# A change to a kernel

A Trainium2 kernel in Tile for eight cores. Each change is traced through the code before it is run; then its result is given, and at the end why.

## The inputs

From the reference program:

~~~python
D_MODEL = 1024
BATCH = 1
SEQ = 1024
DEPTH = 1
CHUNK = 64
HEAD_DIM = 64
N_HEADS_A = 8
N_HEADS_B = 8
WIDTH_A = N_HEADS_A * HEAD_DIM
WIDTH_B = N_HEADS_B * HEAD_DIM
LEFT_CHUNKS = 8
BAND = (LEFT_CHUNKS + 1) * CHUNK
REL_CLIP = 256
N_REL = 2 * REL_CLIP + 1
SB_BLOCK = 128
D_FF = -(-8 * D_MODEL // (3 * 256)) * 256
IN_COLS = 3 * WIDTH_A + 3 * WIDTH_B + 2 * D_MODEL
DEEPNORM_ALPHA = (2 * DEPTH) ** 0.25
DEEPNORM_BETA = (8 * DEPTH) ** -0.25
LN_EPS = 1e-5
kernel_name = "hybrid_chunk_relbias_stickbreaking_deepnorm"
_drawn_inputs = setup_float32
def setup_float32(seed: int = 0) -> dict:
    key = jax.random.key(0)
    ks = jax.random.split(key, 16)
    D = D_MODEL
    x = jax.random.normal(ks[0], (BATCH, SEQ, D), jnp.float32)
    w_in = jax.random.normal(ks[1], (DEPTH, D, IN_COLS), jnp.float32) * D ** -0.5
    col_scale = jnp.concatenate([
        jnp.ones((2 * WIDTH_A,)), jnp.full((WIDTH_A,), DEEPNORM_BETA),
        jnp.ones((2 * WIDTH_B,)), jnp.full((WIDTH_B,), DEEPNORM_BETA),
        jnp.ones((2 * D,))]).astype(jnp.float32)
    w_in = w_in * col_scale
    b_gate = 0.01 * jax.random.normal(ks[2], (DEPTH, 2 * D), jnp.float32)
    rel_bias = 0.1 * jax.random.normal(ks[3], (DEPTH, N_HEADS_A, N_REL), jnp.float32)
    w_proj_a = jax.random.normal(ks[4], (DEPTH, WIDTH_A, D), jnp.float32) * WIDTH_A ** -0.5
    w_proj_b = jax.random.normal(ks[5], (DEPTH, WIDTH_B, D), jnp.float32) * WIDTH_B ** -0.5
    w_out = jax.random.normal(ks[6], (DEPTH, D, D), jnp.float32) * (D ** -0.5 * DEEPNORM_BETA)
    ln1_g = 1.0 + 0.02 * jax.random.normal(ks[7], (DEPTH, D), jnp.float32)
    ln1_b = 0.02 * jax.random.normal(ks[8], (DEPTH, D), jnp.float32)
    w_ffn_in = jax.random.normal(ks[9], (DEPTH, D, 2 * D_FF), jnp.float32) * D ** -0.5
    w_ffn_out = jax.random.normal(ks[10], (DEPTH, D_FF, D), jnp.float32) * (D_FF ** -0.5 * DEEPNORM_BETA)
    ln2_g = 1.0 + 0.02 * jax.random.normal(ks[11], (DEPTH, D), jnp.float32)
    ln2_b = 0.02 * jax.random.normal(ks[12], (DEPTH, D), jnp.float32)
    return {"x": x, "w_in": w_in, "b_gate": b_gate, "rel_bias": rel_bias,
            "w_proj_a": w_proj_a, "w_proj_b": w_proj_b, "w_out": w_out,
            "ln1_g": ln1_g, "ln1_b": ln1_b, "w_ffn_in": w_ffn_in,
            "w_ffn_out": w_ffn_out, "ln2_g": ln2_g, "ln2_b": ln2_b}
def setup_float32(seed=0):
    import zlib
    import numpy as np
    out = dict(_drawn_inputs(seed))
    spreads = {}
    factors = {'b_gate': 64.0,
     'rel_bias': 8.0,
     'w_proj_a': 3.309,
     'ln1_g': 2.749,
     'ln1_b': 2.86,
     'ln2_g': 7.991,
     'ln2_b': 8.159}
    for name, (base, spread) in spreads.items():
        noise = np.random.default_rng([zlib.crc32(name.encode()), seed]).standard_normal(out[name].shape)
        drawn = base * np.exp(spread * noise) if base else spread * noise
        out[name] = __import__('jax').numpy.asarray(drawn.astype(out[name].dtype))
    for name, factor in factors.items():
        out[name] = (out[name] * factor).astype(out[name].dtype)
    return out
def setup_inputs():
    return {k: jnp.asarray(v).astype(jnp.bfloat16) for k, v in setup_float32(0).items()}
~~~

## The kernel

This version passes the check below.

~~~python
from concourse import mybir
import concourse.bass as bass
from concourse.libnrt import PhysicalAddress, get_dma_mask_from_physical, logical_to_physical_core_id
from concourse.kernels.custom_comms.operand import DstId, remote_transfer
NODE = 128
ALPHA = 2.0 ** 0.25
EPS = 1e-5
NEG = -1e30
DEPTH = 3
def input_shard_spec():
    return {"w_ffn_out": (None, "hbm", None)}
def plan(node):
    return [logical_to_physical_core_id(l, node, trn_type="TRN2") for l in range(NODE)]
def p2p(tc, cc, sem, sends_of, cap=16):
    for arm in tc.SwitchCoreId([mybir.EngineType.Pool], n=4 * NODE):
        phys = plan(arm.node_id_4 & 1)
        lg = arm.logical % NODE
        rank = lg % 8
        me = phys[lg]
        sends = sends_of(rank)
        taken = 0
        trs = []
        per = min(cap, 16 // max(1, len(sends)))
        for (d, s, o) in sends:
            pd = phys[lg - rank + d]
            free = get_dma_mask_from_physical(me, pd) & ~taken
            mine = [e for e in range(16) if free >> e & 1][:per]
            assert len(mine) == per, (hex(free), per)
            m = sum(1 << e for e in mine)
            taken |= m
            pa = PhysicalAddress.from_phys(pd)
            trs.append(remote_transfer(dst_ids=[DstId(rid=pa.rid, pnc=pa.pnc)], dma_engine_mask=m,
                                       remote_sem=sem.sem, src=s, dst=o))
        if trs:
            cc.remote_dma_fused(trs)
def kernel(tc, ins, outs):
    nc = tc.nc
    bf = mybir.dt.bfloat16
    f32 = mybir.dt.float32
    A = mybir.AluOpType
    F = mybir.ActivationFunctionType
    out = outs[0]
    G = [list(range(8))]
    x, w_in = ins["x"], ins["w_in"]
    pid = nc.partition_id()
    half = pid % 2
    import contextlib
    es = contextlib.ExitStack()
    with es:
        big = es.enter_context(tc.sbuf_pool(name="big", bufs=1))
        one = es.enter_context(tc.sbuf_pool(name="one", bufs=1))
        wk = es.enter_context(tc.sbuf_pool(name="wk", bufs=2))
        psp = es.enter_context(tc.psum_pool(name="psp", bufs=6))
        psb = es.enter_context(tc.psum_pool(name="psb", bufs=1))
        dram = es.enter_context(tc.tile_pool(name="dram", bufs=1, space=bass.MemoryType.DRAM))
        BT = dict(xs="b0", fi1="b0", xT="b1", fi2="b1", wg0="b2", fo0="b2", wg1="b3", fo1="b3", wp="b4", fin0="b4",
                  wo="b5", fin1="b5", fi0="b6")
        def btile(name):
            return big.tile([128, 8, 1024], bf, name=name, tag=BT[name])
        def ps(shape, dt=f32, name="ps"):
            t = psp.tile([128, 512 if dt == f32 else 1024], dt, name=name, tag="ps")
            if len(shape) == 2:
                return t[:, 0:shape[1]]
            return t[:, 0:shape[1] * shape[2]].rearrange("p (a b) -> p a b", a=shape[1])
        ident = one.tile([128, 128], bf, name="ident")
        nc.gpsimd.memset(ident[:], 1.0)
        nc.gpsimd.affine_select(out=ident[:], in_=ident[:], compare_op=A.is_equal, fill=0.0, base=0,
                                pattern=[[-1, 128]], channel_multiplier=1)
        tri = one.tile([128, 128], bf, name="tri")
        nc.gpsimd.memset(tri[:], -1.0)
        nc.gpsimd.affine_select(out=tri[:], in_=tri[:], compare_op=A.is_ge, fill=0.0, base=0,
                                pattern=[[-1, 128]], channel_multiplier=1)
        dmask = one.tile([128, 128], bf, name="dmask")
        nc.gpsimd.memset(dmask[:], NEG)
        nc.gpsimd.affine_select(out=dmask[:], in_=dmask[:], compare_op=A.is_ge, fill=0.0, base=0,
                                pattern=[[-1, 128]], channel_multiplier=1)
        nones = one.tile([128, 128], bf, name="nones")
        nc.gpsimd.memset(nones[:], -1.0)
        id64 = one.tile([128, 64], f32, name="id64")
        nc.vector.tensor_copy(id64[:], ident[:, 0:64])
        onesf = one.tile([128, 128], f32, name="onesf")
        nc.vector.memset(onesf[:], 1.0)
        avg = one.tile([128, 1], bf, name="avg")
        nc.vector.memset(avg[:], 1.0 / 1024)
        mhalf = one.tile([128, 1], f32, name="mhalf")
        nc.vector.memset(mhalf[:], -0.5)
        es.enter_context(tc.manual_schedule(engines={mybir.EngineType.PE, mybir.EngineType.Activation,
                                                     mybir.EngineType.DVE, mybir.EngineType.Pool}))
        hist = []
        def wdma(o, i):
            d = nc.sync.dma_start(out=o, in_=i)
            if len(hist) >= DEPTH:
                tc.add_manual_dep(d.ins, hist[-DEPTH].ins.name,
                                  mybir.DependencyInfo(mybir.DependencyClass.Sync, mybir.DependencyReason.DATA),
                                  reason="throttle")
            hist.append(d)
        warm = one.tile([128, 512], bf, name="warm", tag="h")
        nc.vector.memset(warm[:], 0.0)
        pwm = ps([128, 512], name="pwm")
        for _ in range(4):
            nc.tensor.matmul(pwm, warm[:, 0:128], warm[:], start=True, stop=True)
        xs = btile("xs")
        xT = btile("xT")
        nc.vector.memset(xT[:, :, 0:1], 0.0)
        rrow = one.tile([1, 768], bf, name="rrow", tag="snd")
        rtmp = one.tile([1, 513], bf, name="rtmp", tag="sp1_0")
        vec = one.tile([32, 128], bf, name="vec")
        wqkv = one.tile([128, 3, 8, 2, 64], bf, name="wqkv", tag="wqkv")
        hk = one.tile([128, 640], bf, name="hk")
        nc.scalar.dma_start(out=rtmp[:], in_=ins["rel_bias"][0, bass.ds(pid, 1), :])
        def ldx(b):
            nc.sync.dma_start(out=xs[:, b, :], in_=x[0, b * 128:(b + 1) * 128, :])
        def ldw(j):
            for ab in range(2):
                nc.sync.dma_start(out=wqkv[:, j, :, ab, :],
                                  in_=w_in[0, :, bass.ds(pid * 64 + (ab * 3 + j) * 512, 64)].rearrange("(k p) n -> p k n", p=128))
        ldx(0); ldx(1); ldw(0); ldx(2); ldx(3); ldw(1); ldx(4); ldx(5); ldw(2); ldx(6); ldx(7)
        qA = one.tile([128, 1024], bf, name="qA", tag="qA")
        qB = one.tile([128, 1024], bf, name="qB", tag="qB")
        kA = one.tile([128, 1024], bf, name="kA")
        kB = one.tile([128, 1024], bf, name="kB")
        RB = [one.tile([128, 512], bf, name=f"RB{i}") for i in range(7)]
        nc.vector.memset(qB[0:64, :], 0.0)
        nc.vector.memset(qA[64:128, :], 0.0)
        nc.vector.memset(kA[64:128, :], 0.0)
        nc.vector.memset(kB[0:64, :], -1.0)
        nc.vector.tensor_copy(rrow[:, 0:384], rtmp[:, 129:513])
        nc.vector.tensor_copy(rrow[:, 384:768], rtmp[:, 512:513].to_broadcast([1, 384]))
        src = rrow[:]
        nc.gpsimd.dma_start(out=vec[0:16, :], in_=ins["b_gate"][0, :].rearrange("(k p) -> k p", p=128))
        nc.gpsimd.dma_start(out=vec[16:24, :], in_=ins["ln1_g"][0, :].rearrange("(k p) -> k p", p=128))
        nc.gpsimd.dma_start(out=vec[24:32, :], in_=ins["ln1_b"][0, :].rearrange("(k p) -> k p", p=128))
        nc.gpsimd.dma_start(out=hk[:], in_=bass.AP(tensor=src.tensor, offset=src.offset, ap=[src.ap[0], [1, 128], [1, 640]]))
        nc.gpsimd.memset(hk[0:64, 0:64], NEG)
        nc.gpsimd.memset(hk[64:128, 576:640], NEG)
        wg = [btile("wg0"), btile("wg1")]
        for j in range(2):
            for k in range(8):
                wdma(wg[j][:, k:k + 1], w_in[0, k * 128:(k + 1) * 128, 3072 + j * 1024:4096 + j * 1024].rearrange("(k p) n -> p k n", p=128))
        wp = btile("wp")
        for j, n in enumerate(("w_proj_a", "w_proj_b")):
            for hh in range(0, 8, 2):
                wdma(wp[j * 64:(j + 1) * 64, hh:hh + 2], ins[n][0, hh * 64:hh * 64 + 128, :].rearrange("(h p) n -> p h n", p=64))
        wo = btile("wo")
        for k in range(8):
            wdma(wo[:, k:k + 1], ins["w_out"][0, k * 128:(k + 1) * 128, :].rearrange("(k p) n -> p k n", p=128))
        GRP = [4, 4, 3]
        fi = []
        fiT = []
        for gI in range(3):
            t = btile(f"fi{gI}")
            fiT.append(t)
            n = GRP[gI] * 128
            v = t[:].rearrange("p (t k) n -> p t (k n)", t=2).rearrange("p t (k n) -> p t k n", k=8)
            for tt in range(2):
                for k in range(0, 8, 2):
                    wdma(v[:, tt, k:k + 2, 0:n],
                         ins["w_ffn_in"][0, k * 128:k * 128 + 256, bass.ds(half * 1408 + (tt * 2816 + gI * 512), n)].rearrange("(k p) n -> p k n", p=128))
            fi.append(v)
        g2 = one.tile([128, 512], bf, name="g2")
        b2 = one.tile([128, 512], bf, name="b2")
        for t, n in ((g2, "ln2_g"), (b2, "ln2_b")):
            for j in range(2):
                wdma(t[j * 64:(j + 1) * 64, :], ins[n][0:1, j * 512:(j + 1) * 512].to_broadcast([64, 512]))
        fo = [btile("fo0"), btile("fo1")]
        def U_fo():
            mark = one.tile([1, 1], bf, name="mark")
            nc.gpsimd.tensor_copy(mark[:], wg[0][0:1, 0, 0:1])
            nc.gpsimd.tensor_copy(mark[:], wg[1][0:1, 0, 0:1])
            for k in range(11):
                wdma(fo[k // 8][:, k % 8:k % 8 + 1], ins["w_ffn_out"][0, k * 128:(k + 1) * 128, :].rearrange("(k p) n -> p k n", p=128))
        V = one.tile([128, 8, 128], bf, name="V")
        PIECES = [(0, 512), (512, 768), (768, 1024)]
        rcvs = {}
        dg = one.tile([128, 2, 64], f32, name="dg")
        nc.gpsimd.memset(dg[:], 0.0)
        x1s = [None, qA[:].rearrange("p (a k r) -> p a k r", a=2, k=8)]
        xrs = []
        for c in range(2):
            xr = one.tile([128, 8, 128], bf, name=f"xr{c}")
            nc.vector.memset(xr[:, :, 64:128], 0.0)
            xrs.append(xr)
        xo = one.tile([128, 8, 2, 64], bf, name="xo")
        ax = one.tile([128, 8, 2, 64], f32, name="ax")
        gt = one.tile([128, 16, 2, 64], bf, name="gt")
        vT = one.tile([128, 32], f32, name="vT")
        bgh = one.tile([128, 16], f32, name="bgh")
        g1x = one.tile([128, 8, 64], bf, name="g1x")
        b1x = one.tile([128, 8, 64], bf, name="b1x")
        def U_vec():
            pvec = ps([128, 32], bf, "pvec")
            nc.tensor.transpose(pvec[:], vec[:], ident[0:32, 0:32])
            nc.vector.tensor_copy(vT[:], pvec[:])
            nc.vector.tensor_scalar(bgh[:], vT[:, 0:16], 0.5, None, op0=A.mult)
            nc.gpsimd.tensor_copy(g1x[:], vT[:, 16:24].unsqueeze(2).to_broadcast([128, 8, 64]))
            nc.gpsimd.tensor_copy(b1x[:], vT[:, 24:32].unsqueeze(2).to_broadcast([128, 8, 64]))
        def U_x(b, act):
            pt = ps([128, 8, 128], bf, "xtp")
            for k in range(8):
                nc.tensor.transpose(pt[:, k, :], xs[:, b, k * 128:(k + 1) * 128], ident[:])
            if act is None:
                nc.vector.tensor_copy(xT[:, 0:5, b * 128:(b + 1) * 128], pt[:, 0:5])
                nc.scalar.copy(xT[:, 5:8, b * 128:(b + 1) * 128], pt[:, 5:8])
            else:
                (nc.scalar.copy if act else nc.vector.tensor_copy)(xT[:, :, b * 128:(b + 1) * 128], pt[:])
        pqs = {}
        def U_q(h, part=None):
            if part != 1:
                pqs[h] = ps([128, 512], name="pq")
            pq = pqs[h]
            w = slice(0, 512) if part is None else slice(part * 256, part * 256 + 256)
            for k in range(8):
                nc.tensor.matmul(pq[:, w], wqkv[:, 0, k].rearrange("p a n -> p (a n)"), xT[:, k, h * 512 + w.start:h * 512 + w.stop], start=k == 0, stop=k == 7)
            if part != 0:
                sl = slice(h * 512, (h + 1) * 512)
                nc.scalar.activation(qA[0:64, sl], pq[0:64], F.Copy, scale=0.125)
                nc.scalar.activation(qB[64:128, sl], pq[64:128], F.Copy, scale=0.125)
        def U_k(h):
            sl = slice(h * 512, (h + 1) * 512)
            pk = ps([128, 512], name="pk")
            for k in range(8):
                nc.tensor.matmul(pk[:], wqkv[:, 1, k].rearrange("p a n -> p (a n)"), xT[:, k, sl], start=k == 0, stop=k == 7)
            nc.vector.tensor_copy(kA[0:64, sl], pk[0:64])
            nc.scalar.copy(kB[64:128, sl], pk[64:128])
        pvs = {}
        def U_v(h, part, act):
            if part == 0:
                pvs[h] = ps([128, 4, 128], name="pv")
            pv = pvs[h]
            for b in range(part * 2, part * 2 + 2):
                for k in range(8):
                    r0 = (h * 4 + b) * 128
                    nc.tensor.matmul(pv[:, b, :], xT[:, k, r0:r0 + 128], wqkv[:, 2, k].rearrange("p a n -> p (a n)"), start=k == 0, stop=k == 7)
            if part == 1:
                (nc.scalar.copy if act else nc.vector.tensor_copy)(V[:, h * 4:(h + 1) * 4, :], pv[:])
        def U_own(c):
            nc.vector.tensor_copy(xo[:, :, c, :], xT[:, :, bass.ds(pid * 64 + c * 512, 64)])
            nc.vector.tensor_scalar(ax[:, :, c, :], xo[:, :, c, :], ALPHA, None, op0=A.mult)
        sp = {}
        def U_z(c, kb):
            q0, q1 = max(kb * 128, c * 512), c * 512 + 512
            pz = ps([128, 512], name="pz")[:, 0:q1 - q0]
            diag = kb * 128 >= c * 512
            nc.tensor.matmul(pz, kB[:, kb * 128:(kb + 1) * 128], qB[:, q0:q1], start=True, stop=not diag)
            if diag:
                nc.tensor.matmul(pz[:, 0:128], ident[:], dmask[:], start=False, stop=True)
            t = one.tile([128, q1 - q0], bf, name=f"sp{c}_{kb}", tag=f"sp{c}_{kb}")
            nc.scalar.activation(t[:], pz, F.Softplus)
            sp[c, kb] = t
        st_ = {}
        def U_As(b):
            k0 = max(0, b - 4)
            n = b + 1 - k0
            S = psb.tile([128, 1024], f32, name="S", tag="S")
            w0 = min(512, n * 128)
            nc.tensor.matmul(S[:, 0:w0], qA[:, b * 128:(b + 1) * 128], kA[:, k0 * 128:k0 * 128 + w0], start=True, stop=True)
            if n == 5:
                nc.tensor.matmul(S[:, 512:640], qA[:, b * 128:(b + 1) * 128], kA[:, k0 * 128 + 512:k0 * 128 + 640], start=True, stop=True)
            W = n * 128
            S2 = wk.tile([128, 640], f32, name="S2")
            mx = wk.tile([128, 1], f32, name="mx")
            nc.vector.tensor_tensor_reduce(S2[:, 0:W], S[:, 0:W], hk[:, 0:W][:, ::-1], 1.0, -3e38, A.add, A.max, mx[:])
            nmx = wk.tile([128, 1], f32, name="nmx")
            nc.vector.tensor_scalar(nmx[:], mx[:], -1.0, None, op0=A.mult)
            st_[b] = (k0, n, W, S2, nmx)
        def U_Ae(b):
            k0, n, W, S2, nmx = st_[b]
            P = wk.tile([128, 640], bf, name="P")
            sm = wk.tile([128, 1], f32, name="sm")
            nc.scalar.activation(P[:, 0:W], S2[:, 0:W], F.Exp, bias=nmx[:], accum_out=sm[:])
            st_[b] = (k0, n, W, P, sm)
        def U_An(b):
            k0, n, W, P, sm = st_[b]
            rs = wk.tile([128, 1], f32, name="rs")
            nc.vector.reciprocal(rs[:], sm[:])
            nc.vector.tensor_scalar(P[:, 0:W], P[:, 0:W], rs[:], None, op0=A.mult)
        def U_At(b):
            k0, n, W, P, sm = st_[b]
            pT = ps([128, 1024], bf, "pT")
            for j in range(n):
                nc.tensor.transpose(pT[:, j * 128:(j + 1) * 128], P[:, j * 128:(j + 1) * 128], ident[:])
            PT = wk.tile([128, 640], bf, name="PT")
            nc.vector.tensor_copy(PT[:, 0:W], pT[:, 0:W])
            st_[b] = (k0, n, PT)
        acc_ = {}
        OTs = {}
        def U_Ap(b):
            c = b // 4
            if b % 4 == 0:
                acc_["OA", c] = ps([128, 512], name="pOA")
                OTs[c] = wk.tile([128, 512], bf, name="OT")
            k0, n, PT = st_[b]
            o = (b % 4) * 128
            for j in range(n):
                nc.tensor.matmul(acc_["OA", c][:, o:o + 128], V[:, k0 + j, :], PT[:, j * 128:(j + 1) * 128], start=j == 0, stop=j == n - 1)
            if b % 4 == 3:
                nc.scalar.copy(OTs[c][0:64, :], acc_["OA", c][0:64])
        w_ = {}
        def U_B1(c, kb):
            top = 4 * c + 3
            q0, q1 = max(kb * 128, c * 512), c * 512 + 512
            diag = kb * 128 >= c * 512
            off = q0 - c * 512
            pw = ps([128, 512], name="pw")
            rhs = qB[:, q0:q1] if kb == top else acc_[c, kb][:, off:512]
            nc.tensor.matmul(pw[:, off:512], kB[:, kb * 128:(kb + 1) * 128], rhs, start=True, stop=False)
            if diag:
                nc.tensor.matmul(pw[:, off:off + 128], ident[:], dmask[:], start=False, stop=False)
            nc.tensor.matmul(pw[:, off:512], tri[:], sp[c, kb][:], start=False, stop=True)
            w = wk.tile([128, 512], bf, name="w")
            nc.scalar.activation(w[:, off:512], pw[:, off:512], F.Exp)
            w_[c, kb] = w
        def U_rb(c, ids):
            for i in ids:
                nc.vector.tensor_copy(RB[i][64:128, :], qB[64:128, c * 512:c * 512 + 512])
        sh = {}
        def U_sh(c, kb):
            s1 = sp[c, kb]
            t = wk.tile([64, 512], bf, name="sh")
            nc.gpsimd.tensor_copy(t[:, 0:s1.shape[1]], s1[64:128, :])
            sh[c, kb] = t
        def U_acc(c, kb):
            top = 4 * c + 3
            off = max(kb * 128, c * 512) - c * 512
            ao = max(0, (kb + 1) * 128 - c * 512)
            na = RB[(top - 1 - kb + 3 * c) % 7]
            s1 = sp[c, kb + 1]
            s2 = sh[c, kb + 1][:, 0:512 - ao]
            if kb == top - 1:
                nc.vector.tensor_tensor(na[0:64, ao:512], s2, s1[0:64, :], op=A.add)
            else:
                nc.vector.tensor_tensor(na[0:64, ao:512], acc_[c, kb + 1][0:64, ao:512], s1[0:64, :], op=A.add)
                nc.vector.tensor_tensor(na[0:64, ao:512], na[0:64, ao:512], s2, op=A.add)
            if ao > off:
                nc.gpsimd.memset(na[0:64, off:ao], 0.0)
            acc_[c, kb] = na
        def U_B2(c, kb):
            top = 4 * c + 3
            off = max(kb * 128, c * 512) - c * 512
            if kb == top:
                acc_["OB", c] = ps([128, 512], name="pOB")
            nc.tensor.matmul(acc_["OB", c][:, off:512], V[:, kb, :], w_[c, kb][:, off:512], start=kb == top, stop=kb == 0, skip_group_check=True)
        OTrs = {}
        def U_A2A(c):
            OT = OTs[c]
            (nc.scalar.copy if c else nc.vector.tensor_copy)(OT[64:128, :], acc_["OB", c][64:128])
            OTr = wk.tile([128, 8, 64], bf, name="OTr")
            with tc.collective(replica_groups=G, shared_outs=[OTr[:]], sems=1, stream=f"a{c}") as cc:
                (r,) = cc.sems
                n = cc.remote_dma_broadcast_einops(OTr[:], OT[:].rearrange("p (s f) -> p s f", s=8), remote_sem=r,
                                                   rearrange="R p S f -> S p R f")
                cc.wait_inc(r, n, acquire=[OTr[:]])
            OTrs[c] = OTr
        pgs = {}
        def U_g(m4):
            pg = ps([128, 4, 128], name="pg")
            for mm in range(4):
                m = m4 * 4 + mm
                for k in range(8):
                    nc.tensor.matmul(pg[:, mm, :], wg[m // 8][:, k, (m % 8) * 128:(m % 8 + 1) * 128],
                                     xo[:, k].rearrange("p c r -> p (c r)"), start=k == 0, stop=k == 7)
            pgs[m4] = pg
        def U_gt(m4):
            for mm in range(4):
                m = m4 * 4 + mm
                nc.scalar.activation(gt[:, m].rearrange("p c r -> p (c r)"), pgs[m4][:, mm, :], F.Tanh, bias=bgh[:, m:m + 1], scale=0.5)
        ms = {}
        def U_M1(c):
            OTr = OTrs[c]
            pa = ps([128, 8, 64], name="pa")
            pb = ps([128, 8, 64], name="pb")
            for m in range(8):
                for h in range(8):
                    nc.tensor.matmul(pa[:, m, :], wp[0:64, h, m * 128:(m + 1) * 128], OTr[0:64, h, :], start=h == 0, stop=h == 7)
                    nc.tensor.matmul(pb[:, m, :], wp[64:128, h, m * 128:(m + 1) * 128], OTr[64:128, h, :], start=h == 0, stop=h == 7)
            za = wk.tile([128, 8, 64], f32, name="za")
            zb = wk.tile([128, 8, 64], f32, name="zb")
            z = wk.tile([128, 8, 64], bf, name="z")
            nc.vector.scalar_tensor_tensor(za[:], gt[:, 0:8, c, :], 1.0, pa[:], op0=A.add, op1=A.mult)
            nc.vector.scalar_tensor_tensor(zb[:], gt[:, 8:16, c, :], 1.0, pb[:], op0=A.add, op1=A.mult)
            nc.vector.tensor_tensor(z[:], za[:], zb[:], op=A.add)
            ms[c] = z
        def U_M2(c):
            z = ms[c]
            pm = ps([128, 8, 64], name="pm")
            for m in range(8):
                for k in range(8):
                    nc.tensor.matmul(pm[:, m, :], wo[:, k, m * 128:(m + 1) * 128], z[:, k, :], start=k == 0, stop=k == 7)
            rr = wk.tile([128, 2, 8, 64], bf, name="rr", bufs=1)
            nc.vector.scalar_tensor_tensor(rr[:, 0], pm[:], 0.5, ax[:, :, c, :], op0=A.mult, op1=A.add)
            nc.vector.tensor_tensor(rr[:, 1], rr[:, 0], rr[:, 0], op=A.mult)
            ms[c] = rr
        def U_M3(c):
            rr = ms[c]
            pst = ps([128, 512], name="pst")
            for j in range(2):
                for k in range(8):
                    nc.tensor.matmul(pst[0:64, j:j + 1], rr[:, j, k, :], avg[:], start=k == 0, stop=k == 7)
            st = wk.tile([64, 4], f32, name="st")
            nc.vector.tensor_copy(st[:, 0:2], pst[0:64, 0:2])
            nc.vector.scalar_tensor_tensor(st[:, 2:3], st[:, 0:1], -1.0, st[:, 0:1], op0=A.mult, op1=A.mult)
            nc.vector.scalar_tensor_tensor(st[:, 3:4], st[:, 1:2], EPS, st[:, 2:3], op0=A.add, op1=A.add)
            rstd = wk.tile([64, 2], f32, name="rstd")
            nc.gpsimd.tensor_tensor(rstd[:, 0:1], st[:, 3:4], mhalf[0:64], op=A.pow)
            nc.vector.tensor_scalar(dg[0:64, 0, :], id64[0:64], rstd[:, 0:1], None, op0=A.mult)
            nc.vector.scalar_tensor_tensor(rstd[:, 1:2], st[:, 0:1], -1.0, rstd[:, 0:1], op0=A.mult, op1=A.mult)
            nc.vector.tensor_scalar(dg[0:64, 1, :], id64[0:64], rstd[:, 1:2], None, op0=A.mult)
        def U_M4(c):
            rr = ms[c]
            pbc = ps([128, 2, 64], name="pbc")
            nc.tensor.matmul(pbc, onesf[:], dg[:].rearrange("p a n -> p (a n)"), start=True, stop=True)
            d1 = wk.tile([128, 8, 64], f32, name="za")
            d2 = wk.tile([128, 8, 64], bf, name="z")
            d3 = wk.tile([128, 8, 64], bf, name="d3", bufs=1)
            if c == 0:
                x1s[0] = one.tile([128, 2, 8, 64], bf, name="x10", tag="wqkv")[:]
            x1 = x1s[c]
            nc.vector.tensor_tensor(d1[:], rr[:, 0], pbc[:, 0:1, :].to_broadcast([128, 8, 64]), op=A.mult)
            nc.vector.tensor_tensor(d2[:], d1[:], pbc[:, 1:2, :].to_broadcast([128, 8, 64]), op=A.add)
            nc.vector.tensor_tensor(d3[:], d2[:], g1x[:], op=A.mult)
            nc.vector.tensor_tensor(x1[:, 0], d3[:], b1x[:], op=A.add)
            with tc.collective(replica_groups=G, shared_outs=[x1[:, 1]], sems=1, stream=f"g{c}") as cc:
                (rsem,) = cc.sems
                p2p(tc, cc, rsem, lambda k: [(k ^ 1, x1[:, 0].rearrange("p k r -> p (k r)"), x1[:, 1].rearrange("p k r -> p (k r)"))])
                cc.wait_inc(rsem, 16, acquire=[x1[:, 1]])
            nc.gpsimd.tensor_copy(xrs[c][:, :, 0:64], x1[:, 0])
        hs = {}
        fs = {}
        def fmm(c, gI, tt, pp, sides=None):
            x1 = x1s[c]
            for mm in range(GRP[gI]):
                for k in range(8):
                    w = fi[gI][:, tt, k, mm * 128:(mm + 1) * 128]
                    if sides is None:
                        nc.tensor.matmul(pp[:, mm, :], w, x1[:, :, k, :], start=k == 0, stop=k == 7)
                    else:
                        nc.tensor.matmul(pp[:, mm, sides * 64:sides * 64 + 64], w, x1[:, sides, k, :], start=k == 0, stop=k == 7)
        def U_F0(c):
            h = hs[c] = one.tile([128, 11, 128], bf, name=f"h{c}", tag=["h", "wqkv"][c])
            pg = ps([128, 4, 128], name="fg")
            pu = ps([128, 4, 128], name="fu")
            for side in range(2):
                fmm(c, 0, 0, pg, side)
                fmm(c, 0, 1, pu, side)
            t = wk.tile([128, 4, 128], f32, name="za")
            nc.scalar.activation(t[:], pg, F.Tanh, scale=0.5)
            h1 = wk.tile([128, 4, 128], f32, name="zb")
            nc.vector.scalar_tensor_tensor(h1[:], t[:], 1.0, pg, op0=A.add, op1=A.mult)
            nc.vector.scalar_tensor_tensor(h[:, 0:4], h1[:], 0.5 / ALPHA, pu, op0=A.mult, op1=A.mult)
        def U_Fg(c, gI):
            x1 = x1s[c]
            if gI == 0:
                hs[c] = one.tile([128, 11, 128], bf, name=f"h{c}", tag=["h", "wqkv"][c])
            nb = GRP[gI]
            pg = ps([128, 4, 128], name="fg")
            fmm(c, gI, 0, pg)
            t = wk.tile([128, 4, 128], f32, name="za")
            nc.scalar.activation(t[:, 0:nb], pg[:, 0:nb], F.Tanh, scale=0.5)
            fs[c] = (pg, t)
        def U_Fu(c, gI):
            x1 = x1s[c]
            h = hs[c]
            nb = GRP[gI]
            pg, t = fs[c]
            pu = ps([128, 4, 128], name="fu")
            fmm(c, gI, 1, pu)
            h1 = wk.tile([128, 4, 128], f32, name="zb")
            nc.vector.scalar_tensor_tensor(h1[:, 0:nb], t[:, 0:nb], 1.0, pg[:, 0:nb], op0=A.add, op1=A.mult)
            nc.vector.scalar_tensor_tensor(h[:, gI * 4:gI * 4 + nb], h1[:, 0:nb], 0.5 / ALPHA, pu[:, 0:nb], op0=A.mult, op1=A.mult)
        def U_F(c, gI):
            U_Fg(c, gI)
            U_Fu(c, gI)
        fin_ = {}
        def U_O(c, q):
            c0, c1 = PIECES[q]
            h = hs[c]
            po = ps([128, 512], name="po")[:, 0:c1 - c0]
            for k in range(11):
                nc.tensor.matmul(po, h[:, k, :], fo[k // 8][:, k % 8, c0:c1], start=k == 0, stop=False, skip_group_check=True)
            for k in range(c0 // 128, c1 // 128):
                nc.tensor.matmul(po[:, k * 128 - c0:k * 128 - c0 + 128], xrs[c][:, k, :], ident[:], start=False, stop=True, skip_group_check=True)
            if q == 0:
                snd = one.tile([128, 1024], bf, name=f"snd{c}", tag="snd")
                v = wk.tile([64, 1024], f32, name="v", bufs=1)
                bs = wk.tile([64, 3, 6], f32, name="bs")
                fin_[c] = (snd, v, bs)
            snd, v, bs = fin_[c]
            sl = slice(c0, c1)
            nc.scalar.activation(snd[64:128, sl], po[64:128], F.Copy, scale=ALPHA)
            if (c, q) not in rcvs:
                for cc_ in range(2):
                    rcvs[cc_, q] = one.tile([64, c1 - c0], bf, name=f"rcv{cc_}{q}", tag=(f"sp1_{q + 1}", ("sp1_0", "sp1_4", "sp0_0")[q])[cc_])[:]
            rcv = rcvs[c, q]
            fin_[c, q] = po
            with tc.collective(replica_groups=G, shared_outs=[rcv], sems=1, stream=f"f{c}{q}") as cc:
                (rsem,) = cc.sems
                p2p(tc, cc, rsem, lambda k: [(k ^ 1, snd[64:128, sl], rcv)])
                cc.wait_inc(rsem, 16, acquire=[rcv])
        def U_Ov(c, q):
            snd, v, bs = fin_[c]
            sl = slice(*PIECES[q])
            nc.vector.scalar_tensor_tensor(v[:, sl], fin_[c, q][0:64], ALPHA, rcvs[c, q], op0=A.mult, op1=A.add)
            nc.vector.bn_stats(bs[:, q, :], v[:, sl])
        def U_La(c):
            snd, v, bs = fin_[c]
            mv = wk.tile([64, 3], f32, name="mv")
            rs = wk.tile([64, 2], f32, name="rs2")
            nc.vector.bn_aggr(mv[:, 0:2], bs[:])
            nc.vector.tensor_scalar(mv[:, 2:3], mv[:, 1:2], EPS, None, op0=A.add)
            nc.gpsimd.tensor_tensor(rs[:, 0:1], mv[:, 2:3], mhalf[0:64], op=A.pow)
            fin_[c] = (v, mv, rs)
        def U_Lb(c):
            v, mv, rs = fin_[c]
            nc.vector.scalar_tensor_tensor(rs[:, 1:2], mv[:, 0:1], -1.0, rs[:, 0:1], op0=A.mult, op1=A.mult)
            fin = [t[:].rearrange("p a b -> p (a b)")[:, 0:2048].rearrange("p (k n) -> p k n", k=8) for t in ((wp, wo), (fiT[0], fiT[1]))[c]]
            y = [wk.tile([128, 256], bf, name=f"y{j}", tag="P") for j in range(2)]
            y2 = [one.tile([128, 256], bf, name=f"y2{c}{j}", tag=f"y2{j}") for j in range(2)]
            for e in range(2):
                nc.vector.tensor_scalar(y[0][e * 64:e * 64 + 64, :], v[:, e * 512:e * 512 + 256], rs[:, 0:1], rs[:, 1:2], op0=A.mult, op1=A.add)
                nc.scalar.activation(y[1][e * 64:e * 64 + 64, :], v[:, e * 512 + 256:e * 512 + 512], F.Identity, scale=rs[:, 0:1], bias=rs[:, 1:2])
            for j in range(2):
                nc.vector.tensor_tensor(y2[j][:], y[j][:], g2[:, j * 256:j * 256 + 256], op=A.mult)
                nc.vector.tensor_tensor(y2[j][:], y2[j][:], b2[:, j * 256:j * 256 + 256], op=A.add)
            with tc.collective(replica_groups=G, shared_outs=fin, sems=2, stream=f"o{c}") as cc:
                for j in range(2):
                    p2p(tc, cc, cc.sems[j], lambda k: [(0, y2[j][:], fin[j][:, k, :])], cap=8)
                for j in range(2):
                    for arm in tc.SwitchCoreId([mybir.EngineType.Pool], n=4 * NODE):
                        if arm.logical % 8 == 0:
                            cc.wait_inc(cc.sems[j], 64, acquire=[fin[j]])
            for j in range(2):
                for e, eng in enumerate((nc.sync, nc.scalar if c else nc.sync)):
                    eng.dma_start(out=out[0, c * 512:c * 512 + 512, e * 512 + j * 256:e * 512 + j * 256 + 256].rearrange("(r p) n -> p r n", p=64),
                                  in_=fin[j][e * 64:(e + 1) * 64])
        U_x(0, False); U_x(1, None); U_x(2, False); U_q(0, 0); U_x(3, None)
        U_q(0, 1); U_k(0)
        U_x(4, False); U_x(5, False); U_As(0); U_Ae(0); U_v(0, 0, True)
        U_An(0); U_As(1); U_Ae(1); U_x(6, False); U_At(0); U_x(7, None)
        U_An(1); U_As(2); U_v(0, 1, True); U_Ae(2); U_At(1); U_rb(0, range(3))
        U_An(2); U_As(3); U_Ae(3); U_q(1); U_At(2); U_Ap(0); U_Ap(1); U_An(3); U_own(0); U_own(1)
        U_k(1); U_At(3); U_Ap(2)
        U_z(0, 3); U_z(0, 2); U_z(0, 1); U_Ap(3); U_z(0, 0)
        for kb in (3, 2, 1):
            U_sh(0, kb); U_acc(0, kb - 1)
        U_v(1, 0, False); U_z(1, 7); U_z(1, 6); U_z(1, 5); U_v(1, 1, False); U_z(1, 4); U_z(1, 3)
        U_As(4); U_z(1, 2); U_z(1, 1); U_z(1, 0); U_vec(); U_g(0)
        U_rb(1, (3, 4, 5, 6))
        for kb in (7, 6, 5, 4):
            U_sh(1, kb); U_acc(1, kb - 1)
        U_B1(0, 3); U_B1(0, 2); U_g(1); U_B2(0, 3); U_B1(0, 1); U_B2(0, 2); U_B1(0, 0); U_B2(0, 1)
        U_Ae(4); U_As(5); U_gt(0); U_B2(0, 0); U_A2A(0)
        U_An(4); U_Ae(5); U_gt(1); U_g(2); U_At(4); U_rb(1, (0, 1, 2))
        U_An(5); U_As(6); U_B1(1, 7); U_Ae(6); U_gt(2); U_Ap(4); U_g(3); U_At(5); U_B2(1, 7)
        U_An(6); U_As(7); U_B1(1, 6); U_Ae(7); U_Ap(5); U_B1(1, 5); U_gt(3); U_B2(1, 6); U_At(6)
        U_sh(1, 3); U_acc(1, 2); U_B1(1, 4); U_B2(1, 5); U_An(7); U_sh(1, 2); U_acc(1, 1); U_M1(0)
        U_Ap(6); U_B1(1, 3); U_B2(1, 4); U_At(7); U_sh(1, 1); U_acc(1, 0)
        U_M2(0)
        U_B1(1, 2); U_B2(1, 3)
        U_M3(0)
        U_Ap(7); U_B1(1, 1); U_B2(1, 2)
        U_M4(0)
        U_B1(1, 0); U_B2(1, 1); U_B2(1, 0); U_A2A(1); U_fo()
        U_F0(0)
        U_M1(1)
        U_F(0, 1)
        U_M2(1)
        U_Fg(0, 2); U_M3(1); U_Fu(0, 2); U_M4(1)
        for q in range(3):
            U_O(0, q)
        U_Fg(1, 0); U_Ov(0, 0); U_Ov(0, 1); U_Ov(0, 2); U_La(0); U_Fu(1, 0); U_Lb(0); U_F(1, 1); U_F(1, 2)
        for q in range(3):
            U_O(1, q)
            U_Ov(1, q)
        U_La(1); U_Lb(1)
~~~

## The check

Each version is built for the chip and then run in the instruction-level simulator with its race detector on. The run must end, and the outputs must be finite and agree with the reference within bounds. A version can fail by a data race, a semaphore race, a deadlock, NaN or inf, wrong values, a read of memory that it has not written, or a refusal by the build. The simulator fills memory that was never written with NaN and refuses most reads of bytes that still belong to an earlier tile. Tile gives a tile its slot at its first write; tiles of one tag take their slots in the order in which the code first writes them, while other ready work may be reordered; a deadlock over slots is found when the kernel is built.

## Change 1, to the kernel above

~~~diff
--- before.py
+++ after.py
@@ -54,7 +54,7 @@
         psb = es.enter_context(tc.psum_pool(name="psb", bufs=1))
         dram = es.enter_context(tc.tile_pool(name="dram", bufs=1, space=bass.MemoryType.DRAM))
         BT = dict(xs="b0", fi1="b0", xT="b1", fi2="b1", wg0="b2", fo0="b2", wg1="b3", fo1="b3", wp="b4", fin0="b4",
-                  wo="b5", fin1="b5", fi0="b6")
+                  wo="b5", fin1="b5", xT1="b6", fi0="b6")
         def btile(name):
             return big.tile([128, 8, 1024], bf, name=name, tag=BT[name])
         def ps(shape, dt=f32, name="ps"):
@@ -102,6 +102,8 @@
         xs = btile("xs")
         xT = btile("xT")
         nc.vector.memset(xT[:, :, 0:1], 0.0)
+        xT1 = btile("xT1")[:].rearrange("p a b -> p (a b)")[:, 0:4096].rearrange("p (k R r) -> p k R r", k=8, R=8)
+        xT1v = xT1.rearrange("p k R r -> p k (R r)")
         rrow = one.tile([1, 768], bf, name="rrow", tag="snd")
         rtmp = one.tile([1, 513], bf, name="rtmp", tag="sp1_0")
         vec = one.tile([32, 128], bf, name="vec")
@@ -114,7 +116,10 @@
             for ab in range(2):
                 nc.sync.dma_start(out=wqkv[:, j, :, ab, :],
                                   in_=w_in[0, :, bass.ds(pid * 64 + (ab * 3 + j) * 512, 64)].rearrange("(k p) n -> p k n", p=128))
-        ldx(0); ldx(1); ldw(0); ldx(2); ldx(3); ldw(1); ldx(4); ldx(5); ldw(2); ldx(6); ldx(7)
+        ldx(0); ldx(1); ldw(0); ldx(2); ldx(3); ldw(1)
+        for c in range(2):
+            nc.sync.dma_start(out=xs[c * 64:(c + 1) * 64, 4, :], in_=x[0, bass.ds(pid * 64 + c * 512, 64), :])
+        ldw(2)
         qA = one.tile([128, 1024], bf, name="qA", tag="qA")
         qB = one.tile([128, 1024], bf, name="qB", tag="qB")
         kA = one.tile([128, 1024], bf, name="kA")
@@ -180,7 +185,7 @@
             xr = one.tile([128, 8, 128], bf, name=f"xr{c}")
             nc.vector.memset(xr[:, :, 64:128], 0.0)
             xrs.append(xr)
-        xo = one.tile([128, 8, 2, 64], bf, name="xo")
+        xo = one.tile([128, 2, 8, 64], bf, name="xo")
         ax = one.tile([128, 8, 2, 64], f32, name="ax")
         gt = one.tile([128, 16, 2, 64], bf, name="gt")
         vT = one.tile([128, 32], f32, name="vT")
@@ -210,7 +215,7 @@
             pq = pqs[h]
             w = slice(0, 512) if part is None else slice(part * 256, part * 256 + 256)
             for k in range(8):
-                nc.tensor.matmul(pq[:, w], wqkv[:, 0, k].rearrange("p a n -> p (a n)"), xT[:, k, h * 512 + w.start:h * 512 + w.stop], start=k == 0, stop=k == 7)
+                nc.tensor.matmul(pq[:, w], wqkv[:, 0, k].rearrange("p a n -> p (a n)"), xT[:, k, w] if h == 0 else xT1v[:, k, w], start=k == 0, stop=k == 7)
             if part != 0:
                 sl = slice(h * 512, (h + 1) * 512)
                 nc.scalar.activation(qA[0:64, sl], pq[0:64], F.Copy, scale=0.125)
@@ -219,7 +224,7 @@
             sl = slice(h * 512, (h + 1) * 512)
             pk = ps([128, 512], name="pk")
             for k in range(8):
-                nc.tensor.matmul(pk[:], wqkv[:, 1, k].rearrange("p a n -> p (a n)"), xT[:, k, sl], start=k == 0, stop=k == 7)
+                nc.tensor.matmul(pk[:], wqkv[:, 1, k].rearrange("p a n -> p (a n)"), xT[:, k, sl] if h == 0 else xT1v[:, k, :], start=k == 0, stop=k == 7)
             nc.vector.tensor_copy(kA[0:64, sl], pk[0:64])
             nc.scalar.copy(kB[64:128, sl], pk[64:128])
         pvs = {}
@@ -229,13 +234,21 @@
             pv = pvs[h]
             for b in range(part * 2, part * 2 + 2):
                 for k in range(8):
-                    r0 = (h * 4 + b) * 128
-                    nc.tensor.matmul(pv[:, b, :], xT[:, k, r0:r0 + 128], wqkv[:, 2, k].rearrange("p a n -> p (a n)"), start=k == 0, stop=k == 7)
+                    nc.tensor.matmul(pv[:, b, :], xT[:, k, b * 128:b * 128 + 128] if h == 0 else xT1v[:, k, b * 128:b * 128 + 128], wqkv[:, 2, k].rearrange("p a n -> p (a n)"), start=k == 0, stop=k == 7)
             if part == 1:
                 (nc.scalar.copy if act else nc.vector.tensor_copy)(V[:, h * 4:(h + 1) * 4, :], pv[:])
         def U_own(c):
-            nc.vector.tensor_copy(xo[:, :, c, :], xT[:, :, bass.ds(pid * 64 + c * 512, 64)])
-            nc.vector.tensor_scalar(ax[:, :, c, :], xo[:, :, c, :], ALPHA, None, op0=A.mult)
+            nc.vector.tensor_scalar(ax[:, :, c, :], xo[:, c], ALPHA, None, op0=A.mult)
+        def U_xo():
+            pt = ps([128, 8, 128], bf, "xtp")
+            for k in range(8):
+                nc.tensor.transpose(pt[:, k, :], xs[:, 4, k * 128:(k + 1) * 128], ident[:])
+            nc.vector.tensor_copy(xo[:, 1], pt[:, :, 64:128])
+            nc.scalar.copy(xo[:, 0], pt[:, :, 0:64])
+            with tc.collective(replica_groups=G, shared_outs=[xT1], sems=1, stream="xg") as cc:
+                (r,) = cc.sems
+                n = cc.remote_dma_broadcast_einops(xT1, xo[:, 1], remote_sem=r, repeat="R p k r -> S p k R r")
+                cc.wait_inc(r, n, acquire=[xT1])
         sp = {}
         def U_z(c, kb):
             q0, q1 = max(kb * 128, c * 512), c * 512 + 512
@@ -358,7 +371,7 @@
                 m = m4 * 4 + mm
                 for k in range(8):
                     nc.tensor.matmul(pg[:, mm, :], wg[m // 8][:, k, (m % 8) * 128:(m % 8 + 1) * 128],
-                                     xo[:, k].rearrange("p c r -> p (c r)"), start=k == 0, stop=k == 7)
+                                     xo[:, :, k, :], start=k == 0, stop=k == 7)
             pgs[m4] = pg
         def U_gt(m4):
             for mm in range(4):
@@ -534,12 +547,11 @@
                                   in_=fin[j][e * 64:(e + 1) * 64])
         U_x(0, False); U_x(1, None); U_x(2, False); U_q(0, 0); U_x(3, None)
         U_q(0, 1); U_k(0)
-        U_x(4, False); U_x(5, False); U_As(0); U_Ae(0); U_v(0, 0, True)
-        U_An(0); U_As(1); U_Ae(1); U_x(6, False); U_At(0); U_x(7, None)
+        U_As(0); U_Ae(0); U_v(0, 0, True); U_xo()
+        U_An(0); U_As(1); U_Ae(1); U_z(0, 3); U_z(0, 2); U_At(0)
         U_An(1); U_As(2); U_v(0, 1, True); U_Ae(2); U_At(1); U_rb(0, range(3))
-        U_An(2); U_As(3); U_Ae(3); U_q(1); U_At(2); U_Ap(0); U_Ap(1); U_An(3); U_own(0); U_own(1)
-        U_k(1); U_At(3); U_Ap(2)
-        U_z(0, 3); U_z(0, 2); U_z(0, 1); U_Ap(3); U_z(0, 0)
+        U_An(2); U_As(3); U_z(0, 1); U_z(0, 0); U_Ae(3); U_At(2); U_Ap(0); U_Ap(1); U_q(1); U_An(3); U_own(0); U_own(1)
+        U_At(3); U_Ap(2); U_k(1); U_Ap(3)
         for kb in (3, 2, 1):
             U_sh(0, kb); U_acc(0, kb - 1)
         U_v(1, 0, False); U_z(1, 7); U_z(1, 6); U_z(1, 5); U_v(1, 1, False); U_z(1, 4); U_z(1, 3)
~~~

### Trace

Step 1. Hunks in order.
- `BT` gains `xT1="b6"`. Tag `b6` in pool `big` (bufs=1) previously held only `fi0`.
- `xT1 = btile("xT1")` is created with views `xT1` [128,8,8,64] and `xT1v` [128,8,512].
- Loads: `ldx(4..7)` go. Two 64-row loads fill `xs[:, 4, :]` with the core's own rows.
- `xo` becomes [128,2,8,64].
- `U_q`, `U_k` and `U_v` read `xT1v` for h=1.
- `U_own` loses its copy. `U_xo` is new: transposes, two evacuations, and a broadcast collective "xg" with one semaphore.
- `U_g` reads `xo[:, :, k, :]`.
- The schedule drops `U_x(4..7)`, adds `U_xo`, and moves `U_z(0,*)`, `U_q(1)` and `U_k(1)`.

Step 2. Loads. For c=0, partitions 0-63 of `xs[:, 4]` receive rows pid*64 to pid*64+63. For c=1, partitions 64-127 receive rows 512+pid*64 onward. With pid=7 the last row is 512+448+63=1023, in bounds. `xs` blocks 5 to 7 are never written. Readers of `xs` are `U_x(0..3)` and `U_xo` (block 4), so no unwritten block is read.

Step 3. `U_xo` values. `pt[:, k, :]` is the transpose of `xs[:, 4, k*128:(k+1)*128]`, so columns 0-63 are c=0 tokens and 64-127 are c=1 tokens. `xo[:, 1]` takes `pt[:, :, 64:128]` and `xo[:, 0]` takes 0:64, so the halves match. `pt` is 8×128 bf16 = 2048 bytes, one bank. VectorE and ScalarE both read that bank; the PSUM page makes simultaneous reads a collision, but Tile's bank tracking serializes two engines on one bank within a tensor.

Step 4. Broadcast layout. The source is `xo[:, 1]`, p k r = 128,8,64; the destination is p k R r. Sender R=0 fills tokens 512-575, R=3 fills 704-767, R=7 fills 960-1023. `xT1v` flattens (R r), so column j is token 512+j. `U_q(1)` uses `xT1v[:, k, 0:512]`; `U_k(1)` uses all 512; `U_v` with h=1, b=3 uses columns 384-511, tokens 896-1023. The indices agree. The wait is on the returned `n`, with `acquire=[xT1]`.

Step 5. `U_g`. `xo[:, :, k, :]` is [128,2,64] in order c, r, 128 columns, into `pg[:, mm, :]` of 128 columns. `U_gt` views `gt[:, m]` as (c r), the same order. `U_own` runs after `U_xo` and reads `xo[:, c]`, [128,8,64], into `ax[:, :, c, :]`, also [128,8,64]. Both close.

Step 6. Moved `U_z(0,3)` and `U_z(0,2)`. They read `kB` and `qB` columns below 512, written by `U_k(0)` and `U_q(0,1)`, which precede them, plus `dmask`. `U_acc(0,*)` and `U_B1(0,*)` still come after all four `U_z(0,*)`. As for PSUM slots, between `U_v(0,0)` and `U_v(0,1)` the live `pv` sits beside short-lived `xtp`, `pz`, `pz` and `pT`; six buffers suffice.

Step 7. Slot order on `b6`. Which of `xT1` and `fi0` is first written by the code? `btile("xT1")` only makes the tile; the slot comes at the first write. After that line come two `rearrange` views and no write. The first writer of `xT1` is `remote_dma_broadcast_einops(xT1, xo[:, 1], ...)` inside `U_xo`, which is called in the schedule at the bottom. The first writer of `fi0` is `wdma(v[:, tt, k:k + 2, 0:n], ...)` in the loop `for gI in range(3)`, with gI=0, tt=0, k=0. That loop executes in the body, well before the schedule lines. So `fi0` is first written before `xT1` in code order.

Step 8. Comparison with the other shared big tags. On `b1`, `xT` has `nc.vector.memset(xT[:, :, 0:1], 0.0)` immediately after its creation, so its first write precedes the `fi2` loads even though `U_x(0, ...)` runs much later. On `b0`, `ldx(0)` writes `xs` before `fi1`. On `b2` and `b3`, the `wg` loads precede `U_fo`. `xT1` alone has no early write. No memset names `xT1` anywhere in the diff.

Step 9. Consequence by hand. `b6` has one slot. `fi0` takes it with its first load; nothing holds that load back on this tag. `xT1` then needs the slot released by `fi0`. The release depends on all accessors of `fi0`: the matmuls in `U_F0(0)`, those in `U_Fg(1, 0)` and `U_Fu(1, 0)`, and the use of `fiT[0]` as `fin` in `U_Lb(1)`. The broadcast in `U_xo` therefore waits for the end of the kernel.

Step 10. Do those accessors depend on `xT1`? `manual_schedule` names PE, Activation, DVE and Pool, so their code order is kept. On PE, `U_q(1)` reads `xT1v` and precedes `U_F0(0)` in the schedule. `U_q(1)` needs the broadcast; the broadcast needs the slot; the slot needs `U_F0(0)` and later work, which sits behind `U_q(1)` on PE. Data says the same: `U_Fg(1, 0)` needs `x1s[1]`, which needs the second half's attention, which reads `V` and `kA` made from `xT1`. The cycle closes whatever the order of ready work.

Step 11. Could the scheduler give `xT1` the slot first by reordering? The stated rule is that tiles of one tag are first written in the order in which the code writes them, so `xT1` cannot overtake `fi0`. The SP queue holding the loads is not in `manual_schedule`, but reordering there does not reverse the order within the tag.

Step 12. Remaining places. The `b6` tile has the shape `fi0` already had, so no space is added. `xs` still precedes `fi1` on `b0`, and is released after `U_xo`'s transposes, which do not need `xT1`.

Step 13. Weighing. Layout, indices and semaphore counts of the gather close. The slot order on `b6` does not: `fi0` is written first and cannot be released until work that needs `xT1` is done. This holds on every schedule and would be met while the kernel is built, before any value exists. The forecast is a deadlock over slots.

Verdict before the run: it deadlocks (chance of passing: 4 in 100).

### Result

The version deadlocked.

~~~text
concourse.bass_interp.DeadlockException: Deadlock detected!
Tile xT1_149 (needed by I-387, InstRemoteDMABroadcastHostgenTriggerAnt from kernel.py::248) is waiting for a slot of tag 'b6' of pool 'big' (bufs=1); all of that tag's slots are held by fi0_227.
Tile fo0_260 (needed by I-1775, InstDMACopy from kernel.py::91) is waiting for a slot of tag 'b2' of pool 'big' (bufs=1); all of that tag's slots are held by wg0_191.
If the tiles on a line above must be live at the same time, raise bufs= for their tag or give some of them another tag.
Core 0, ins I-388, InstRegisterAlu from kernel.py::248 deadlocked waiting for instruction I-387, InstRemoteDMABroadcastHostgenTriggerAnt from kernel.py::248 to start in instruction I-388
Core 0, ins I-389, InstRemoteDMABroadcastHostgenTriggerAnt from kernel.py::250 deadlocked waiting for instruction I-387, InstRemoteDMABroadcastHostgenTriggerAnt from kernel.py::248 to complete in instruction I-389
Core 0, ins I-389, InstRemoteDMABroadcastHostgenTriggerAnt from kernel.py::250 deadlocked waiting for instruction I-388, InstRegisterAlu from kernel.py::248 to start in instruction I-389
Core 0, ins I-390, InstRemoteWaitInc from kernel.py::251 deadlocked waiting for instruction I-389, InstRemoteDMABroadcastHostgenTriggerAnt from kernel.py::250 to complete in instruction I-390
Core 0, ins I-390, InstRemoteWaitInc from kernel.py::251 deadlocked waiting for instruction I-387, InstRemoteDMABroadcastHostgenTriggerAnt from kernel.py::248 to complete in instruction I-390
Core 0, ins I-491, InstMatmult from kernel.py::218 deadlocked waiting for instruction I-390, InstRemoteWaitInc from kernel.py::251 to complete in instruction I-491
Core 0, ins I-491, InstMatmult from kernel.py::218 deadlocked waiting for instruction I-389, InstRemoteDMABroadcastHostgenTriggerAnt from kernel.py::250 to complete in instruction I-491
[cut]
~~~

## Trying a fix

Steps 7 to 10 found this fault: `xT1_149`, needed by broadcast I-387, waits on `b6` behind `fi0_227`, whose first `wdma` comes earlier. `xT1` needs a first write ahead of that loop, as `xT` has. The `fo0_260` line likely follows from `U_g` being stuck.

~~~diff
--- before.py
+++ after.py
@@ -105,4 +105,5 @@
         xT1 = btile("xT1")[:].rearrange("p a b -> p (a b)")[:, 0:4096].rearrange("p (k R r) -> p k R r", k=8, R=8)
         xT1v = xT1.rearrange("p k R r -> p k (R r)")
+        nc.vector.memset(xT1v[:, :, 0:1], 0.0)
         rrow = one.tile([1, 768], bf, name="rrow", tag="snd")
         rtmp = one.tile([1, 513], bf, name="rtmp", tag="sp1_0")
~~~

The memset gives `xT1` the slot of `b6` first, and `fi0` then waits for the last matmul of `U_v(1, 1)`. The `fi0` loads hold later throttled loads, but `wg`, `wp` and `wo` precede them and nothing before that release needs `fi1`, `fi2` or `fo`. The memset touches bytes that peers write; the collective's readiness must order it, as for `qA`. The gather's values have not yet run. Chance of passing: 85 in 100.

The patched version passed the check.

The run confirms that an early first write of `xT1` removes the ring on `b6`, and that the gather's values pass; the patched version was not run on a chip. The patch cures the fault. It gives up the early `fi0` loads: they, and the throttled loads chained behind them, now wait for the last `xT1` readers. Issuing the `fi0` loads after `U_xo` would be another place to mend.

## Why change 1 failed

By the rules given with the check, a tile takes its slot at its first write, and tiles of one tag take it in the order in which the code first writes them. Before the change `fi0` was the only tenant of `b6` and had no other tile's release to wait for. The change added a second tenant to that one slot without an early write, and creating a tile claims nothing.

On a chip. The build stops while the instructions are being ordered, so no program exists and nothing reaches a chip.

The trace in hindsight. Step 7 decided it: `fi0` is written by the `wdma` loop before `U_xo` runs. It names the einops call as the first writer of `xT1`, but the message puts the first claim on the slot at line 248, the `with tc.collective(...)` line two lines above; the order against `fi0` is the same. Steps 9 and 10 follow the ring. Its last leg, from `U_q(1)` to the readers of `fi0`, is read from the code, not from the printed message. The result bears out step 11: `xT1` did not overtake `fi0`. The pass of the patched version supports the layout and index checks of steps 2 to 5, since its diff changes nothing there.

To carry over. When a change puts a new tile on a tag that then has more tiles than slots, such as a bufs=1 tag that already has a tile, compare the first writes of the tiles in code order, not the lines that create them. If the tile needed first is written second, check whether any use of the other tile depends on it.
